# A change to a kernel

A Trainium2 kernel in Tile. Each change is traced through the code before it is run; then its result is given, and at the end why.

## The inputs

From the reference program:

~~~python
D_MODEL = 1024
BATCH = 1
SEQ = 1024
DEPTH = 1
GRID_W = 64
CTX_LEN = 256
D_MIX = D_MODEL
D_SGU = D_MIX // 2
SGU_HEADS = 4
SGU_HEAD_DIM = D_SGU // SGU_HEADS
CHUNK = 128
D_LRU = D_MIX - D_SGU
LRU_HEADS = 8
LRU_HEAD_DIM = D_LRU // LRU_HEADS
CONV_W = 4
CONV_PAD = (1, 2)
RG_C = 8.0
N_EXPERTS = 16
EC_FACTOR = 2
D_EXPERT = 2048
N_MOD = 6
D_IN = 2 * D_SGU + 2 * D_LRU
EPS = 1e-6
kernel_name = "hybrid_sgu_rglru_ecmoe_dit"
_drawn_inputs = setup_inputs
def setup_inputs(seed: int = 0) -> dict:
    key = jax.random.key(seed)
    ks = jax.random.split(key, 32)
    f32 = jnp.float32
    def nrm(k, shape, scale):
        return jax.random.normal(k, shape, f32) * scale
    a0 = jax.random.uniform(ks[20], (DEPTH, 2, D_LRU), f32, 0.9, 0.999)
    p = a0 ** (1.0 / RG_C)
    rg_lam = jnp.log(p) - jnp.log1p(-p)
    return {
        "x": nrm(ks[0], (BATCH, SEQ, D_MODEL), 1.0),
        "c": nrm(ks[1], (BATCH, D_MODEL), 1.0),
        "ctx": nrm(ks[2], (BATCH, CTX_LEN, D_MODEL), 1.0),
        "c_ctx": nrm(ks[3], (D_MODEL,), 1.0),
        "w_mod": nrm(ks[4], (DEPTH, D_MODEL, N_MOD * D_MODEL), 0.5 * D_MODEL ** -0.5),
        "b_mod": nrm(ks[5], (DEPTH, N_MOD * D_MODEL), 0.02),
        "norm1_g": 1.0 + nrm(ks[6], (DEPTH, D_MODEL), 0.02),
        "norm2_g": 1.0 + nrm(ks[7], (DEPTH, D_MODEL), 0.02),
        "w_in": nrm(ks[8], (DEPTH, D_MODEL, D_IN), D_MODEL ** -0.5),
        "sgu_g": 1.0 + nrm(ks[9], (DEPTH, D_SGU), 0.02),
        "sgu_w": nrm(ks[10], (DEPTH, SGU_HEADS, CHUNK, CHUNK), CHUNK ** -0.5),
        "sgu_b": 1.0 + nrm(ks[11], (DEPTH, SGU_HEADS, CHUNK), 0.02),
        "conv_w": nrm(ks[12], (DEPTH, CONV_W, D_LRU), CONV_W ** -0.5),
        "conv_b": nrm(ks[13], (DEPTH, D_LRU), 0.02),
        "rg_wa": nrm(ks[14], (DEPTH, 2, LRU_HEADS, LRU_HEAD_DIM, LRU_HEAD_DIM), LRU_HEAD_DIM ** -0.5),
        "rg_ba": nrm(ks[15], (DEPTH, 2, D_LRU), 0.02),
        "rg_wi": nrm(ks[16], (DEPTH, 2, LRU_HEADS, LRU_HEAD_DIM, LRU_HEAD_DIM), LRU_HEAD_DIM ** -0.5),
        "rg_bi": nrm(ks[17], (DEPTH, 2, D_LRU), 0.02),
        "rg_lam": rg_lam,
        "w_out": nrm(ks[18], (DEPTH, D_MIX, D_MODEL), D_MIX ** -0.5),
        "w_router": nrm(ks[19], (DEPTH, D_MODEL, N_EXPERTS), D_MODEL ** -0.5),
        "w1": nrm(ks[21], (DEPTH, N_EXPERTS, D_MODEL, D_EXPERT), D_MODEL ** -0.5),
        "w3": nrm(ks[22], (DEPTH, N_EXPERTS, D_MODEL, D_EXPERT), D_MODEL ** -0.5),
        "w2": nrm(ks[23], (DEPTH, N_EXPERTS, D_EXPERT, D_MODEL), D_EXPERT ** -0.5),
        "final_g": 1.0 + nrm(ks[24], (D_MODEL,), 0.02),
    }
def setup_inputs(seed=0):
    import zlib
    import numpy as np
    out = dict(_drawn_inputs(seed))
    spreads = {}
    factors = {'norm1_g': 4.958,
     'norm2_g': 8.0,
     'sgu_g': 8.0,
     'sgu_b': 8.0,
     'rg_ba': 8.0,
     'rg_bi': 8.0,
     'final_g': 2.839}
    for name, (base, spread) in spreads.items():
        noise = np.random.default_rng([zlib.crc32(name.encode()), seed]).standard_normal(out[name].shape)
        drawn = base * np.exp(spread * noise) if base else spread * noise
        out[name] = __import__('jax').numpy.asarray(drawn.astype(out[name].dtype))
    for name, factor in factors.items():
        out[name] = (out[name] * factor).astype(out[name].dtype)
    return out
~~~

## The kernel

This version passes the check below. Parts that the changes do not touch are left out, as marked.

~~~python
from contextlib import ExitStack
import concourse.bass as bass
import concourse.tile as tile
from concourse import mybir
from concourse._compat import with_exitstack
F32 = mybir.dt.float32
F32R = mybir.dt.float32r
BF = mybir.dt.bfloat16
I32 = mybir.dt.int32
AF = mybir.ActivationFunctionType
OP = mybir.AluOpType
AX = mybir.AxisListType
S = 1024
D = 1024
CTX = 256
NE = 16
FE = 2048
P = 128
CAP = 128
EPS = 1e-6
RAW = 12
LA = 2
class Two:
    def __init__(self, tiles, n):
        self.tiles, self.n = tiles, n
    def __getitem__(self, ix):
        i = ix[1]
        if isinstance(i, slice):
            h = i.start // self.n
            assert (i.stop - 1) // self.n == h
            i = slice(i.start - h * self.n, i.stop - h * self.n)
        else:
            h, i = divmod(i, self.n)
        return self.tiles[h][(ix[0], i) + tuple(ix[2:])]
@with_exitstack
def hybrid_layer(ctx, tc, x, c, ctxt, c_ctx, w_mod, b_mod, norm1_g, norm2_g, w_in, sgu_g, sgu_w,
# ... lines 37 to 39 left out
    V, A, PE, G = nc.vector, nc.scalar, nc.tensor, nc.gpsimd
    x = x[0]
    ctxt = ctxt[0]
    out = out[0]
    w_mod, w_in, w_out, w_router = w_mod[0], w_in[0], w_out[0], w_router[0]
    w1, w3, w2 = w1[0], w3[0], w2[0]
    con = ctx.enter_context(tc.tile_pool(name="con", bufs=1))
    rawp = ctx.enter_context(tc.tile_pool(name="raw", bufs=RAW))
    psp = ctx.enter_context(tc.tile_pool(name="ps", bufs=8, space=bass.MemoryType.PSUM))
    drp = ctx.enter_context(tc.tile_pool(name="dr", bufs=1, space=bass.MemoryType.DRAM))
    ctx.enter_context(tc.manual_schedule())
    x2d = drp.tile([S, D], F32, name="x2d")
    hx2d = drp.tile([S, D], F32, name="hx2d")
    def bank(shape, name):
        return psp.tile(shape, F32, name=name, tag="bk")
    def raw(shape, dt, name):
        return rawp.tile(shape, dt, name=name, tag="raw")
    def raw2(shape, dt, name):
        n = shape[1] // 2
        return Two([raw([shape[0], n] + shape[2:], dt, name) for _ in range(2)], n)
    units, ready, pieces = [], {}, []
    nsplit, nused = [0], [0]
    def load_next(n=1, queue=nc.sync):
        for _ in range(n):
            which, w, e, u = pieces.pop(0)
            q, h = divmod(u, 2)
            r = 4096 // w.shape[2]
            t = raw([P, 2048], F32, "raw")
            src = w[e, q * P * r:(q + 1) * P * r, :].rearrange("(p k) f -> p (k f)", p=P)
            queue.dma_start(t, src[:, h * 2048:(h + 1) * 2048])
            units.append(((which, e, u), t))
    def plan(which, w, e):
        pieces.extend((which, w, e, u) for u in range(8))
    def load(which, w, e):
        plan(which, w, e)
        while pieces:
            load_next()
    def presplit(n, eng, pool=None):
        while nsplit[0] < min(len(units), n):
            s = units[nsplit[0]][1]
            hi = (pool or sp).tile([P, 2048], F32R, name="hi")
            lo = (pool or sp).tile([P, 2048], F32R, name="lo")
            A.activation(hi, s, AF.Copy)
            eng.tensor_tensor(lo, s, hi, op=OP.subtract)
            ready[nsplit[0]] = (hi, lo)
            nsplit[0] += 1
    def unit(key):
        n = nused[0]
        nused[0] += 1
        assert units[n][0] == key
        presplit(max(n + 1 + LA, min(n + 3 + LA, 8)), V)
        return ready.pop(n)
    plan("1", w1, 0)
    plan("3", w3, 0)
    ph1 = ExitStack()
    wbs, bps, p0s = ExitStack(), ExitStack(), ExitStack()
    wb = wbs.enter_context(tc.tile_pool(name="wb", bufs=2, side="right"))
    bp = bps.enter_context(tc.tile_pool(name="bp", bufs=1, side="right"))
    p0 = p0s.enter_context(tc.tile_pool(name="p0", bufs=1, side="right"))
    prm = p0.tile([72, P], F32, name="prm")
    prm2 = p0.tile([56, P], F32, name="prm2")
# ... lines 101 to 106 left out
    def wblk(n):
        if n // 2 not in wraw:
            t = wb.tile([P, 8, 2 * P], F32, name="wraw")
            col = wcols[n // 2]
            nc.sync.dma_start(t, w_in[:, col:col + 2 * P].rearrange("(k p) f -> p k f", p=P))
            wraw[n // 2] = t
        return wraw[n // 2][:, :, (n % 2) * P:(n % 2 + 1) * P]
    wm0 = {}
    ctx_sb = p0.tile([P, 2, D], F32, name="ctx_sb")
# ... lines 116 to 126 left out
    jp = con.tile([P, P], I32, name="jp")
    G.iota(jp, pattern=[[1, P]], base=0, channel_multiplier=-1)
    ident = con.tile([P, P], F32, name="ident")
    V.tensor_scalar(ident, jp, 0.0, None, op0=OP.is_equal)
    iota_s = con.tile([P, P], F32, name="iota_s")
    G.iota(iota_s, pattern=[[1, P]], base=0, channel_multiplier=0,
           allow_small_or_imprecise_dtypes=True)
    tv = con.tile([P, 8, NE, 2], F32, name="tv")
# ... lines 135 to 144 left out
    ones = con.tile([P, 2], F32, name="ones")
    V.memset(ones, 1.0)
    pos = con.tile([P, 8, NE], F32, name="pos")
    epst = con.tile([P, 1], F32, name="epst")
    V.memset(epst, EPS)
    stat = con.tile([P, 3, 10], F32, name="stat")
    prmT = con.tile([P, P], F32, name="prmT")
    cc = p0.tile([P, 16], F32, name="cc")
    pp = bank([P, P], "pp")
    PE.transpose(pp[:, :16], prm[:16], ident[:16, :16])
    V.tensor_copy(cc, pp[:, :16])
    def rstd(dst, ssq, m, n, gap=lambda: None):
        V.tensor_scalar(m, ssq, 1.0 / n, EPS, op0=OP.mult, op1=OP.add)
        A.activation(dst, m, AF.Ln)
        A.activation(dst, dst, AF.Exp, scale=-0.5)
        gap()
        V.tensor_mul(m, m, dst)
        gap()
        V.tensor_mul(m, m, dst)
        gap()
        V.tensor_scalar(m, m, -0.5, 1.5, op0=OP.mult, op1=OP.add)
        gap()
        V.tensor_mul(dst, dst, m)
    cs = con.tile([P, 8, 2], F32, name="cs")
    sc = p0.tile([P, 16], F32, name="sc")
    A.activation(sc, cc, AF.Exp, scale=-1.0)
    V.tensor_scalar(sc, sc, 1.0, None, op0=OP.add)
# ... lines 172 to 174 left out
    cs4 = p0.tile([P, 8, 4], F32R, name="cs4")
    V.tensor_copy(cs4[:, :, 0:2], cs)
    V.tensor_sub(cs4[:, :, 2:4], cs, cs4[:, :, 0:2])
    mrow = p0.tile([4, 2048], F32, name="mrow")
    junk = p0.tile([P, D], F32, name="junk")
    def row_sq(v, o):
        A.activation(junk, v, AF.Square, accum_out=stat[:, 0, o:o + 1])
    def row_ln(o, n):
        G.tensor_scalar(stat[:, 1, o:o + n], stat[:, 0, o:o + n], 1.0 / D, EPS, op0=OP.mult, op1=OP.add)
        A.activation(stat[:, 2, o:o + n], stat[:, 1, o:o + n], AF.Ln)
        A.activation(stat[:, 2, o:o + n], stat[:, 2, o:o + n], AF.Exp, scale=-0.5)
    def row_nr(o, n):
        m, r = stat[:, 1, o:o + n], stat[:, 2, o:o + n]
        G.tensor_tensor(m, m, r, op=OP.mult)
        G.tensor_tensor(m, m, r, op=OP.mult)
        G.tensor_scalar(m, m, -0.5, 1.5, op0=OP.mult, op1=OP.add)
        G.tensor_tensor(r, r, m, op=OP.mult)
    def row_nrm(v, o):
        V.tensor_scalar(v, v, stat[:, 2, o:o + 1], None, op0=OP.mult)
    lam = prmT[:, 72:80]
    lt = p0.tile([P, 4, 8], F32, name="lt")
    c8 = con.tile([P, 2, 8], F32, name="c8")
# ... lines 197 to 214 left out
    def wsplit(n, eng=V):
        t = wblk(n)
        hi = wb.tile([P, 8, P], F32R, name="wh")
        lo = wb.tile([P, 8, P], F32R, name="wl")
        A.activation(hi, t, AF.Copy)
        eng.tensor_tensor(lo, t, hi, op=OP.subtract)
        return hi, lo
    pm = [bank([4, 512], "pm") for _ in range(4)]
    ctr = []
    def ctx_t(kp):
        p = bank([P, 2, CTX], "tp")
        for j in range(2):
            k = 2 * kp + j
            for t in range(2):
                PE.transpose(p[:, j, t * P:(t + 1) * P], ctx_sb[:, t, k * P:(k + 1) * P], ident)
        ctr.append(p)
    for k in range(8):
        hi = p0.tile([P, 2048], F32R, name="mhi", bufs=2)
        lo = p0.tile([P, 2048], F32R, name="mlo", bufs=2)
        for c0, n_ in (((0, 4),) if k < 7 else ((0, 1), (1, 1), (2, 1), (3, 1))):
            sl = slice(c0 * 512, (c0 + n_) * 512)
            A.activation(hi[:, sl], wm0[k][:, sl], AF.Copy)
# ... lines 237 to 255 left out
    for n in range(4):
        (A.copy if n % 2 else V.tensor_copy)(mrow[:, n * 512:(n + 1) * 512], pm[n])
    w_ = [wsplit(0), wsplit(1, G)]
    pt = bank([P, 16, 4], "pmt")
    for j in range(16):
        PE.transpose(pt[:, j], mrow[:, j * P:(j + 1) * P], ident[:4, :4])
    ctx_t(3)
    modc = con.tile([P, 16, 2], F32, name="modc")
    V.tensor_tensor(modc, pt[:, :, 0:2], prmT[:, 16:32].unsqueeze(2).to_broadcast([P, 16, 2]), op=OP.add)
    V.tensor_tensor(modc, pt[:, :, 2:4], modc, op=OP.add)
    A1 = con.tile([P, 8, 2], F32, name="A1")
    V.scalar_tensor_tensor(A1, modc[:, 8:16, :], 1.0,
# ... lines 268 to 274 left out
    NR = 6
    ring0 = p0.tile([P, NR, 512], F32, name="mt")
    later, nring = [], [0]
    def drain(n):
        while len(later) > n:
            later.pop(0)()
    def modsplit(srcs, k, s, hi, lo):
        w = 512 // len(srcs)
        n = nring[0]
        t = ring0[:, n % NR]
        for j, src in enumerate(srcs):
            d, sc_, sh_ = t[:, j * w:(j + 1) * w], A1[:, k + j, s:s + 1], sh1[:, k + j, s:s + 1]
            if n in (8, 9, 10, 11, 15, 19):
                A.activation(d, src, AF.Identity, bias=sh_, scale=sc_)
            else:
                V.tensor_scalar(d, src, sc_, sh_, op0=OP.mult, op1=OP.add)
        A.activation(hi, t, AF.Copy)
        if n % 4 == 1 and n > 3:
            G.tensor_tensor(lo, t, hi, op=OP.subtract)
        else:
            later.append(lambda: V.tensor_sub(lo, t, hi))
        nring[0] += 1
        drain(1)
    def cm_mm(p, w, act):
        for k in range(8):
            PE.matmul(p, w[0][:, k], act[0][:, k], start=(k == 0), stop=False)
            PE.matmul(p, w[1][:, k], act[0][:, k], start=False, stop=False)
            PE.matmul(p, w[0][:, k], act[1][:, k], start=False, stop=(k == 7))
    XX, XBT, GS, UU = {}, {}, {}, {}
    mcol = con.tile([P, 4, 8], F32, name="mcol")
    todo = [(g, k) for g in (0, 2, 1, 3) for k in range(8)]
    nload, ndone = [0], [0]
    def mod_load():
        n = nload[0]
        if n < len(todo):
            g, k = todo[n]
            nc.sync.dma_start(ring[:, n % 3], w_mod[k * P:(k + 1) * P, (2 + g) * D:(3 + g) * D])
            nload[0] += 1
    def mod_rows(cnt=1):
        for _ in range(cnt):
            n = ndone[0]
            k = todo[n][1]
            macc, row = ring[:, 3], ring[:, n % 3]
            if k == 0:
                V.tensor_scalar(macc, row, cs[:, k, 0:1], None, op0=OP.mult)
            else:
                V.scalar_tensor_tensor(macc, row, cs[:, k, 0:1], macc, op0=OP.mult, op1=OP.add)
            ndone[0] += 1
            mod_load()
    def mod_cols():
        g = todo[ndone[0] - 1][0]
        p = bank([P, 8, 2], "pm")
        for j in range(8):
            PE.matmul(p[:, j], ring[:, 3, j * P:(j + 1) * P], ones, start=True, stop=True)
        V.tensor_tensor(mcol[:, g], p[:, :, 0], prmT[:, 32 + 8 * g:40 + 8 * g], op=OP.add)
    def xx_mm(b, part, w):
        p = bank([P, 512], "px")
        if part == 0:
            p = p[:, :CTX]
        cm_mm(p, w, (hcT, hxT.get(0), hxT.get(1))[part])
        XX[b, part] = p
    xp = [bank([P, 2, CTX], "px")]
    XX[0, 0], XX[1, 0] = xp[0][:, 0], xp[0][:, 1]
    for hf in range(2):
        hxT[hf] = (raw2([P, 8, 512], F32R, "hxh"), raw2([P, 8, 512], F32R, "hxl"))
    tsrc = {}
    def t_step(u):
        if u < 4:
            tsrc[u] = ctr[u]
            return
        hf, k = divmod(u - 4, 8)
        tsrc[u] = bank([P, 512], "tp")
        for t in range(4):
            PE.transpose(tsrc[u][:, t * P:(t + 1) * P], xh[hf][:, t, k * P:(k + 1) * P], ident)
    def m_step(u):
        p = tsrc.pop(u)
        if u < 4:
            modsplit([p[:, 0], p[:, 1]], 2 * u, 1, hcT[0][:, 2 * u:2 * u + 2].rearrange("p a b -> p (a b)"),
                     hcT[1][:, 2 * u:2 * u + 2].rearrange("p a b -> p (a b)"))
        else:
            hf, k = divmod(u - 4, 8)
            modsplit([p], k, 0, hxT[hf][0][:, k], hxT[hf][1][:, k])
# ... lines 357 to 369 left out
    def sq(t):
        row_sq(xh[t // 4][:, t % 4], t)
    def nrm(*ts):
        for t in ts:
            row_nrm(xh[t // 4][:, t % 4], t)
    def ln(o, n):
        row_ln(o, n)
        row_nr(o, n)
    def lam_all():
        pp = bank([P, 56], "pp")
        PE.transpose(pp, prm2, ident[:56, :56])
        V.tensor_copy(prmT[:, 72:], pp)
        lam_consts()
# ... lines 383 to 385 left out
    after = {1: lambda: (sq(2), sq(3), nrm(0, 1)), 2: lambda: ln(2, 2), 3: lambda: nrm(2, 3),
             4: lambda: sq(4), 5: lambda: sq(5), 6: lambda: sq(6), 7: lambda: (sq(7), ln(4, 4)),
             8: lambda: nrm(4), 9: lambda: (nrm(5), lam_all()), 10: lambda: nrm(6), 11: lambda: nrm(7)}
    done = [0, 0]
    def x_steps(*upto):
        for n in range(2):
            while done[n] <= upto[n]:
                x_step(done[n], n)
                done[n] += 1
# ... lines 395 to 404 left out
    pu = ph1.enter_context(tc.tile_pool(name="pu", bufs=1))
    uT = pu.tile([P, 4, S], F32, name="uT")
    hs = raw2([P, 4, S], F32, "hs")
    gts = ExitStack()
    gp = gts.enter_context(tc.tile_pool(name="gp", bufs=1, side="right"))
    gwh = gp.tile([P, 4, P], F32R, name="gwh")
    gwl = gp.tile([P, 4, P], F32R, name="gwl")
    G.memset(gwh.bitcast(F32), 0.0)
    G.memset(gwl.bitcast(F32), 0.0)
    XB = CTX + S
    gwr = {}
    def load_gw(b):
        t = gp.tile([P, 2, 2, 64], F32, name="gwr", bufs=2)
        for ty, src in enumerate((rg_wa, rg_wi)):
            for hh in range(2):
                nc.sync.dma_start(t[hh * 64:(hh + 1) * 64, ty], src[0, :, 2 * b + hh].rearrange("d i j -> i d j"))
        gwr[b] = t
    def conv(b, part):
        p = XX.pop((b, part))
        if part == 0:
            XBT[b] = gp.tile([P, XB], F32, name="xb", bufs=2)
# ... lines 426 to 430 left out
        def cw(j):
            return prmT[:, 104 + 4 * j + b:105 + 4 * j + b]
        A.activation(dst, p, AF.Identity, bias=prmT[:, 120 + b:121 + b], scale=cw(1))
# ... lines 434 to 439 left out
    XS = {}
    def xb_split(b):
        xb = XBT[b]
        xbh = bp.tile([P, XB], F32R, name="xbh", tag="bh")
        xbl = bp.tile([P, XB], F32R, name="xbl", tag="bl")
        A.activation(xbh, xb, AF.Copy)
        V.tensor_sub(xbl, xb, xbh)
        XS[b] = (xbh, xbl)
    def gw_split(b):
        gr_ = gwr.pop(b)
        for hh in range(2):
            pr_ = slice(hh * 64, (hh + 1) * 64)
            s_ = gr_[pr_].rearrange("p a c j -> p (a c) j")
            A.activation(gwh[pr_, :, pr_], s_, AF.Copy)
            V.tensor_sub(gwl[pr_, :, pr_], s_, gwh[pr_, :, pr_])
    def gates_a(b):
        xb = XBT.pop(b)
        xbh, xbl = XS.pop(b)
        r = gp.tile([P, 2, XB], F32, name="gr")
        i = gp.tile([P, 2, XB], F32, name="gi")
        t = gp.tile([P, 2, XB], F32, name="gt")
        def mm(p, m, s0, n):
            PE.matmul(p, gwh[:, m], xbh[:, s0:s0 + n], start=True, stop=False)
            PE.matmul(p, gwl[:, m], xbh[:, s0:s0 + n], start=False, stop=False)
            PE.matmul(p, gwh[:, m], xbl[:, s0:s0 + n], start=False, stop=True)
# ... lines 465 to 478 left out
        for dr in range(2):
            j = 4 * dr + b
            q = bp.tile([P, XB], F32, name="gq", tag="bh")
# ... lines 482 to 485 left out
    def gates_sqrt(b):
        t = GS[b][2]
        if b < 3:
            gw_split(b + 1)
        A.activation(t[:, 0], t[:, 0], AF.Sqrt)
        if b < 3:
            xb_split(b + 1)
        A.activation(t[:, 1], t[:, 1], AF.Sqrt)
    def gates_b(b):
        r, i, t = GS.pop(b)
        for dr in range(2):
            V.tensor_mul(i[:, dr], i[:, dr], t[:, dr])
            o, a, d = i[:, dr], r[:, dr], i[:, dr]
            if dr:
                o, a, d = o[:, ::-1], a[:, ::-1], d[:, ::-1]
            V.tensor_tensor_scan(o, a, d, 0.0, op0=OP.mult, op1=OP.add)
        V.tensor_add(hs[:, b], i[:, 0, CTX:], i[:, 1, :S])
    def cm_block(n, w):
        UU[n] = [bank([P, 512], "pu") for _ in range(2)]
        for hf in range(2):
            cm_mm(UU[n][hf], w, hxT[hf])
    def u_evac(b):
        p = UU.pop(4 + b)
        for hf in range(2):
            A.activation(uT[:, b, hf * 512:(hf + 1) * 512], p[hf], AF.Copy)
    def load_wv(h):
        t = wb.tile([P, 8, 2 * P], F32, name="wvr", tag="wraw")
        nc.sync.dma_start(t, w_in[:, 512 + h * 256:768 + h * 256].rearrange("(k p) f -> p k f", p=P))
        return t
# ... lines 515 to 564 left out
    pr = ph1.enter_context(tc.tile_pool(name="pr", bufs=1))
    recT = [pr.tile([P, 4, S], F32R, name=n) for n in ("rech", "recl")]
    wvs = ExitStack()
    wvp = wvs.enter_context(tc.tile_pool(name="wvp", bufs=1, side="right"))
    wv = {}
    def split_wv(h, t):
        if h == 0:
            hi = wvp.tile([P, 8, 2 * P], F32R, name="wvh")
            lo = wvp.tile([P, 8, 2 * P], F32R, name="wvl")
# ... lines 574 to 577 left out
        else:
            wv[h] = []
            for k in range(0, 8, 4):
                hi = wb.tile([P, 4, 2 * P], F32R, name="wvh1", tag="wh")
                lo = wb.tile([P, 4, 2 * P], F32R, name="wvl1", tag="wl")
# ... lines 583 to 585 left out
    GG = {}
    def g_gelu(b, hf):
        t = pr.tile([P, 512], F32, name="gg", bufs=2)
        A.activation(t, UU[8 + b][hf], AF.Gelu_apprx_tanh)
        (V if hf else G).tensor_tensor(t, t, hs[:, b, hf * 512:(hf + 1) * 512], op=OP.mult)
        GG[b, hf] = t
    def g_split(b, hf):
        t = GG.pop((b, hf))
        sl = slice(hf * 512, (hf + 1) * 512)
        A.activation(recT[0][:, b, sl], t, AF.Copy)
        V.tensor_sub(recT[1][:, b, sl], t, recT[0][:, b, sl])
    def g_evac(*bs, rows=0):
        hv = [(b, hf) for b in bs for hf in (1, 0)]
        for n, (b, hf) in enumerate(hv):
            if n > 1:
                g_split(*hv[n - 2])
            g_gelu(b, hf)
            mod_rows(rows)
        g_split(*hv[-2])
        g_split(*hv[-1])
    def row_bcast(dst, col):
        for h in range(2):
            p = bank([P, 512], "rb")
            for j in range(4):
                PE.transpose(p[:, j * P:(j + 1) * P],
                             col[:, 4 * h + j:4 * h + j + 1].to_broadcast([P, P]), ident)
            A.activation(dst[h] if isinstance(dst, list) else dst[:, h * 512:(h + 1) * 512], p, AF.Copy)
# ... lines 613 to 615 left out
    g1row = [wvp.tile([P, 512], F32, name=f"g1row{n}") for n in range(2)]
# ... lines 617 to 620 left out
    pv = ph1.enter_context(tc.tile_pool(name="pv", bufs=1))
    vst = pv.tile([P, 3, 32], F32, name="vst")
    PV = {}
    def v_mm(t, h):
        if h == 0:
            PV[t] = bank([P, 512], "pv")
        hi, lo = hxT[t // 4]
        ts = slice((t % 4) * P, (t % 4 + 1) * P)
        o = PV[t][:, h * 256:(h + 1) * 256]
        for k in range(8):
            wh, wl = wv[h][k]
            PE.matmul(o, hi[:, k, ts], wh, start=(k == 0), stop=False)
            PE.matmul(o, hi[:, k, ts], wl, start=False, stop=False)
            PE.matmul(o, lo[:, k, ts], wh, start=False, stop=(k == 7))
    def v_evac(t):
        p = PV.pop(t)
        A.activation(gv[:, t], p, AF.Gelu_apprx_tanh)
        junk = psp.tile([P, 512], F32, name="junk2", tag="bk")
        for h in range(4):
            A.activation(junk[:, h * P:(h + 1) * P], gv[:, t, h * P:(h + 1) * P], AF.Square,
                         accum_out=vst[:, 0, 4 * t + h:4 * t + h + 1])
    def v_norm(h):
        rstd(vst[:, 2, 16 * h:16 * h + 16], vst[:, 0, 16 * h:16 * h + 16], vst[:, 1, 16 * h:16 * h + 16], P)
        for t in range(4 * h, 4 * h + 4):
            g3 = gv[:, t].rearrange("p (h c) -> p h c", h=4)
            V.tensor_tensor(g3, g3, vst[:, 2, 4 * t:4 * t + 4].unsqueeze(2).to_broadcast([P, 4, P]),
                            op=OP.mult)
    SPA = {}
    def spatial_mm(t):
        SPA[t] = p = bank([P, 4, P], "ss")
        for h in range(4):
            PE.matmul(p[:, h], gv[:, t, h * P:(h + 1) * P], wsT[:, h], start=True, stop=True)
    def spatial_ew(t, eng=None):
        p = SPA.pop(t)
        for h in range(4):
            V.scalar_tensor_tensor(gv[:, t, h * P:(h + 1) * P], p[:, h], prmT[:, 124 + h:125 + h],
                                   brow[:, h], op0=OP.mult, op1=OP.add)
        (eng or G).tensor_tensor(uT[:, :, t * P:(t + 1) * P], uT[:, :, t * P:(t + 1) * P],
                        gv[:, t].rearrange("p (h c) -> p h c", h=4), op=OP.mult)
    YH = {}
    def y_split(t):
        yh = pe_.tile([P, 4, P], F32R, name="yh", bufs=2)
        yl = pe_.tile([P, 4, P], F32R, name="yl", bufs=2)
        A.activation(yh, uT[:, :, t * P:(t + 1) * P], AF.Copy)
        (G if t else V).tensor_tensor(yl, uT[:, :, t * P:(t + 1) * P], yh, op=OP.subtract)
        YH[t] = (yh, yl)
    wo = {}
    def load_wo(h):
        return [(k, load_wo2(h, k)) for k in (0, 2)]
    def load_wo2(h, k):
        t = wb.tile([P, 2, D], F32, name="wor", tag="wraw")
        nc.sync.dma_start(t, w_out[h * 512 + k * P:h * 512 + (k + 2) * P].rearrange("(k p) f -> p k f", p=P))
        return t
    def scale_wo(h, ts):
        for k, t in ts:
            for n in range(2):
                v = t[:, :, n * 512:(n + 1) * 512]
                G.tensor_tensor(v, v, g1row[n][:, None, :].to_broadcast([P, 2, 512]), op=OP.mult)
    def split_wo(h, ts):
        wo[h] = (raw2([P, 4, D], F32R, "woh"), raw2([P, 4, D], F32R, "wol"))
        hi, lo = wo[h]
        for k0, t in ts:
            for k in range(2):
                A.activation(hi[:, k0 + k], t[:, k], AF.Copy)
                V.tensor_sub(lo[:, k0 + k], t[:, k], hi[:, k0 + k])
    wsr = wb.tile([P, 4, P], F32, name="wsr", tag="wraw")
# ... lines 687 to 696 left out
    wsT, brow = [pr.tile([P, 512], F32, name="gg", bufs=2).rearrange("p (h q) -> p h q", h=4) for _ in range(2)]
    nc.sync.dma_start(brow.rearrange("p a b -> p (a b)"),
                      bass.AP(tensor=sgu_b.tensor, offset=sgu_b.offset, ap=[[0, P], [1, 512]]))
    p = bank([P, 4, P], "ws")
    for h in range(4):
# ... lines 702 to 730 left out
    split_wo(0, wor0)
    wvs.close()
    wbs.close()
    pes = ExitStack()
    pe_ = pes.enter_context(tc.tile_pool(name="pe", bufs=1, side="right"))
    y_split(0)
# ... lines 737 to 740 left out
    A2 = pe_.tile([P, D], F32, name="A2row")
    SH2 = pe_.tile([P, D], F32, name="SH2row")
    a2c = pe_.tile([P, 8], F32, name="a2c")
    wr = pe_.tile([P, 8, NE], F32, name="wr")
# ... lines 745 to 747 left out
    def x_load(t):
        XR[t] = pe_.tile([P, D], F32, name="xr", bufs=2)
        nc.sync.dma_start(XR[t], x[t * P:(t + 1) * P])
    x_load(0)
    x_load(1)
    load_next(2)
    affs = tv[:, :, :, 1]
    ss = pe_.tile([P, 8, 8], F32, name="ss8")
    groups = ((0,), (1, 2), (3, 4), (5,), (6,), (7,))
    WS, SS = [[pe_.tile([P, 64], F32, name=f"{c_}{i}") for i in range(2)] for c_ in "WS"]
    for w in WS:
        G.memset(w, 0.0)
    WS, SS = [[v_[i % 2][:64 * len(g_)] for i, g_ in enumerate(groups)] for v_ in (WS, SS)]
    tri = pe_.tile([P, P], BF, name="tri")
    V.tensor_scalar(tri, jp, 0.0, None, op0=OP.is_gt)
    oneb = pe_.tile([P, P], BF, name="oneb")
    G.memset(oneb, 1.0)
    pre = [pe_.tile([P, 2, 12, NE], BF, name=f"pre{i}") for i in range(4)]
    for v in pre:
        G.memset(v, 0.0)
    def out_mm(t, h, ks=range(4), ns=(0, 1)):
        ts = slice(t * P, (t + 1) * P)
        if t not in PW:
            PW[t] = [bank([P, 512], "pw") for _ in range(2)]
        yh, yl = (recT[0][:, :, ts], recT[1][:, :, ts]) if h else YH[t]
        pw = PW[t]
        wh, wl = wo[h]
        for k in ks:
# ... lines 776 to 780 left out
            for n in ns:
                PE.matmul(pw[n], yl[:, k], wh[:, k, n * 512:(n + 1) * 512], start=False, stop=en)
    fills = []
    fills2, done2 = [], [0]
    def fill(n=1):
        for _ in range(n):
            if fills and not callable(fills[0]) and done2[0] >= fills[0]:
                fills.pop(0)
            if fills and callable(fills[0]):
                fills.pop(0)()
            if fills2:
                fills2.pop(0)()
                done2[0] += 1
    def wait2():
        fills.append(done2[0] + len(fills2))
    def res_add(t, n):
        xr = XR[t][:, n * 512:(n + 1) * 512]
        V.tensor_add(xr, PW[t][n], xr)
    def qkp(v, q0, nq):
        return v[:, q0 * 256:(q0 + nq) * 256].rearrange("t (q k p) -> t q p k", q=nq, k=2)
    def qpk(v, q0, nq):
        return v[:, q0 * 256:(q0 + nq) * 256].rearrange("t (q p k) -> t q p k", q=nq, k=2)
    def scaled(dst, v, q0, nq):
        G.tensor_tensor(qkp(dst, q0, nq), qpk(v, q0, nq), qpk(A2, q0, nq), op=OP.mult)
    def norm2_a(t):
        xr = XR[t]
        for n in range(2):
            res_add(t, n)
        TM[t] = pe_.tile([P, D], F32, name="tm")
        scaled(TM[t], xr, 0, 4)
        nc.sync.dma_start(x2d[t * P:(t + 1) * P], xr)
        H2[t] = pe_.tile([P, D], F32, name="hx2", bufs=2)
        A.activation(H2[t], xr, AF.Square, accum_out=ss[:, t, 0:1])
    def norm2_b(t):
        hx2 = H2[t]
        tm = TM.pop(t)
        rstd(ss[:, t, 1:2], ss[:, t, 0:1], ss[:, t, 2:3], D, fill)
        fill()
        V.scalar_tensor_tensor(hx2, tm, ss[:, t, 1:2], SH2, op0=OP.mult, op1=OP.add)
        nc.sync.dma_start(hx2d[t * P:(t + 1) * P], hx2)
    HT, PL = {}, {}
    def router_t(t, hs=(0, 1)):
        hx2 = H2[t]
        if t not in HT:
            HT[t] = pe_.tile([P, 8, P], F32, name="hxT2")
        for h in hs:
            p = bank([P, 4, P], "ht")
            for k in range(4):
                PE.transpose(p[:, k], hx2[:, (4 * h + k) * P:(4 * h + k + 1) * P], ident)
            A.activation(HT[t][:, 4 * h:4 * h + 4], p, AF.Copy)
    def router_mm(t):
        hT = HT.pop(t)
        PL[t] = pl = bank([P, NE], "pl")
        for k in range(8):
            PE.matmul(pl, hT[:, k], wr[:, k], start=(k == 0), stop=(k == 7))
    def router_sm(t):
        pl = PL.pop(t)
        V.tensor_reduce(ss[:, t, 4:5], pl, axis=AX.X, op=OP.max, negate=True)
        ex = pe_.tile([P, NE], F32, name="ex", bufs=2)
        A.activation(ex, pl, AF.Exp, bias=ss[:, t, 4:5], accum_out=ss[:, t, 5:6])
        fill()
        V.reciprocal(ss[:, t, 6:7], ss[:, t, 5:6])
        fill()
        V.tensor_scalar(affs[:, t], ex, ss[:, t, 6:7], None, op0=OP.mult)
    def router_w(t):
        pt = bank([NE, P], "pt")
        PE.transpose(pt, affs[:, t], ident)
        i = [t in g_ for g_ in groups].index(True)
        w, st = WS[i], 32 * len(groups[i])
        o = 32 * (t - groups[i][0])
        for h in range(2):
            A.activation(w[o + st * h:o + st * h + NE], pt[:, h * 64:(h + 1) * 64], AF.Copy)
    def bt(n, f):
        nm = "bt" if f is fills else "bt2"
        return pe_.tile([n, CAP], F32, name=nm, bufs=3)
    def q_bitonic(n, v, dst, f=fills):
        h = CAP // 2
        while h:
            o = dst if h == 1 else bt(n, f)
            def step(o=o, v=v, h=h):
                a = v.rearrange("p (n two h) -> p n two h", two=2, h=h)
                b = o.rearrange("p (n two h) -> p n two h", two=2, h=h)
                V.tensor_tensor(b[:, :, 0], a[:, :, 0], a[:, :, 1], op=OP.max)
                V.tensor_tensor(b[:, :, 1], a[:, :, 0], a[:, :, 1], op=OP.min)
            f.append(step)
            v = o
            h //= 2
    def q_sort(i, dst, f=fills):
        s, w = SS[i], WS[i]
        n = s.shape[0] // 2
        for r in range(0, 64, 8):
            f.append(lambda r=r: V.max(s[:, r:r + 8], w))
            if r + 8 < 64:
                f.append(lambda r=r: V.match_replace(w, s[:, r:r + 8], w, -1.0))
        c_ = pe_.tile([n, CAP], F32, name="bc" if f is fills else "bc2")
        def join():
            V.tensor_copy(c_[:, 64:][:, ::-1], s[n:])
            V.tensor_copy(c_[:, :64], s[:n])
        f.append(join)
        q_bitonic(n, c_, dst, f)
    def q_fold(s, dst):
        z = pe_.tile([32, CAP], F32, name="bz")
        m = bt(32, fills)
        fills.append(lambda: V.tensor_copy(z[:, ::-1], s[32:64]))
        fills.append(lambda: V.tensor_tensor(m, s[:32], z, op=OP.max))
        q_bitonic(32, m, dst)
    def q_merge(a, b, dst, f=fills):
        m = bt(32, f)
        f.append(lambda: V.tensor_tensor(m, a, b[:, ::-1], op=OP.max))
        q_bitonic(32, m, dst, f)
    LP = pe_.tile([64, CAP], F32, name="LP")
    LS = [pe_.tile([32, CAP], F32, name=f"LS{i}") for i in range(2)]
    L1, L3, L4, L5 = [pe_.tile([32, CAP], F32, name=f"L{i}") for i in (1, 3, 4, 5)]
# ... lines 894 to 900 left out
    tm = pe_.tile([P, D], F32, name="tm")
    row_bcast(tm, mcol[:, 1])
    V.tensor_copy(qkp(SH2, 0, 4), qpk(tm, 0, 4))
    fgc = con.tile([P, 8], F32, name="fgc")
    fgr = pe_.tile([8, P], F32, name="fgr", tag="bc")
# ... lines 906 to 941 left out
    xr, hx2, tm = XR[7], pe_.tile([P, D], F32, name="hx2", bufs=2), pe_.tile([P, D], F32, name="tm")
# ... lines 943 to 971 left out
    fill(1)
    ph1.close()
    tvr = ctx.enter_context(tc.tile_pool(name="tvp", bufs=1)).tile([P, 8, NE, 4], F32R, name="tvr")
    sp = ctx.enter_context(tc.tile_pool(name="sp", bufs=LA + 1))
# ... lines 976 to 987 left out
    for h in range(2):
        sl = slice(h * 512, (h + 1) * 512)
        V.scalar_tensor_tensor(hx2[:, sl], tm[:, sl], rs, SH2[:, sl], op0=OP.mult, op1=OP.add)
        router_t(7, (h,))
    nc.sync.dma_start(hx2d[7 * P:], hx2)
    load_next(2)
    presplit(1, G)
    router_mm(7)
    fill(12)
    router_sm(7)
    router_w(7)
    A.activation(tvr[:, :, :, 1], affs, AF.Copy)
    for i in (0, 3):
        A.activation(tvr[:, :, :, i], tv[:, :, :, 0], AF.Copy)
    assert not fills
    q_sort(5, L5)
    while fills or fills2:
        fill()
    presplit(2, G)
    m = bt(32, fills)
    V.tensor_tensor(m, LS[0], L5[:, ::-1], op=OP.max)
    T = pe_.tile([32, 1], F32, name="T")
    V.tensor_reduce(T, m, axis=AX.X, op=OP.min)
    V.tensor_sub(tvr[:, :, :, 2], affs, tvr[:, :, :, 1])
    pb = bank([P, 32], "pb")
    PE.transpose(pb, T.to_broadcast([32, P]), ident[:32, :32])
    tbb = pb[:, None, :NE].to_broadcast([P, 8, NE])
    ge = pe_.tile([P, 2, 8, NE], F32, name="ge")
    V.tensor_tensor(pre[0][:, 0, 4:], affs, tbb, op=OP.is_gt)
    V.tensor_tensor(pre[0][:, 1, 4:], affs, tbb, op=OP.is_equal)
    for i in range(3):
        V.tensor_add(pre[i + 1][:, :, 4:], pre[i][:, :, 4:], pre[i][:, :, 4 - 2 ** i:12 - 2 ** i])
# ... lines 1020 to 1025 left out
    PE.matmul(pq, oneb, pre[3][:, 0, 11:12].to_broadcast([P, 8, NE]), start=False, stop=True)
    gt, eq = ge[:, 0], ge[:, 1]
    FAR = 4096.0
    V.scalar_tensor_tensor(gt, pg, -FAR, pre[0][:, 0, 4:], op0=OP.add, op1=OP.mult)
    V.scalar_tensor_tensor(eq, pq, -FAR, pre[0][:, 1, 4:], op0=OP.add, op1=OP.mult)
    V.scalar_tensor_tensor(pos, gt, FAR, eq, op0=OP.add, op1=OP.add)
    presplit(3, G)
    pes.close()
    mp = ctx.enter_context(tc.tile_pool(name="mp", bufs=1))
    sxs = ExitStack()
    sx = sxs.enter_context(tc.tile_pool(name="sx", bufs=2))
    xe, ix, xT, sg, hT = {}, {}, {}, {}, {}
    OH = {}
    def route_oh(e):
        oh = mp.tile([P, 8, P], F32R, name="oh", tag="xe", bufs=2)
        V.tensor_tensor(oh, iota_s[:, None, :].to_broadcast([P, 8, P]),
                        pos[:, :, e:e + 1].to_broadcast([P, 8, P]), op=OP.is_equal)
        OH[e] = oh
    def route(e):
        oh = OH.pop(e)
        p = bank([P, 4], "pr")
        for t in range(8):
            PE.matmul(p, oh[:, t], tvr[:, t, e, :], start=(t == 0), stop=(t == 7))
        i = mp.tile([P, 1], I32, name="ix", bufs=4)
        g = mp.tile([P, 1], F32, name="gate", bufs=4)
        V.tensor_copy(i, p[:, 0:1])
        V.tensor_reduce(g, p[:, 1:3], axis=AX.X, op=OP.add)
        if e == NE - 1:
            V.tensor_copy(ixf, p[:, 0:1])
        ix[e] = (i, g)
        xe[e] = mp.tile([P, D], F32, name="xe", bufs=2)
        G.indirect_dma_start(out=xe[e], out_offset=None, in_=hx2d,
                             in_offset=bass.IndirectOffsetOnAxis(ap=i[:, :1], axis=0))
    def transpose_x(e):
        pool = mb if e % 2 else mp
        hi = pool.tile([P, 8, P], F32R, name="xth")
        lo = pool.tile([P, 8, P], F32R, name="xtl")
        for h in range(2):
            p = bank([P, 4, P], "xp")
            for k in range(4):
                PE.transpose(p[:, k], xe[e][:, (4 * h + k) * P:(4 * h + k + 1) * P], ident)
            A.activation(hi[:, 4 * h:4 * h + 4], p, AF.Copy)
            V.tensor_sub(lo[:, 4 * h:4 * h + 4], p, hi[:, 4 * h:4 * h + 4])
        xT[e] = (hi, lo)
    def up(which, e, mid):
        pt = [bank([P, 512], "h" + which) for _ in range(4)]
        hi, lo = xT[e]
        for k in range(8):
            wh, wl = unit((which, e, k))
            for bs in (((0, 1), (2, 3)) if k == 0 else ((0, 1, 2, 3),)):
                for b in bs:
                    PE.matmul(pt[b], hi[:, k], wh[:, b * 512:(b + 1) * 512], start=(k == 0), stop=False)
                for b in bs:
                    PE.matmul(pt[b], hi[:, k], wl[:, b * 512:(b + 1) * 512], start=False, stop=False)
                for b in bs:
                    PE.matmul(pt[b], lo[:, k], wh[:, b * 512:(b + 1) * 512], start=False, stop=(k == 7))
            if k in mid:
                mid[k]()
        return pt
    def silu(e, pt):
        sg[e] = []
        for b in range(4):
            s = mb.tile([P, 4, P], F32, name="sg", bufs=4)
            A.activation(s.rearrange("t j p -> t p j"), pt[b].rearrange("t (p j) -> t p j", j=4), AF.Silu)
            sg[e].append(s)
    def hidden(e, pt):
        for b in range(4):
            s = sg[e][b]
            V.tensor_mul(s, s, pt[b].rearrange("t (p j) -> t j p", j=4))
    def transpose_h(e, bs):
        for b in bs:
            p = bank([P, 4, P], "hp")
            for j in range(4):
                PE.transpose(p[:, j], sg[e][b][:, j], ident)
            hi = mb.tile([P, 4, P], F32R, name="hth", bufs=4)
            lo = mb.tile([P, 4, P], F32R, name="htl", bufs=4)
            A.activation(hi, p, AF.Copy)
            V.tensor_sub(lo, p, hi)
            hT[e, b] = (hi, lo)
    def down(e, mid={}):
        pt = [bank([P, 512], "ye") for _ in range(2)]
        for u in range(8):
            wh, wl = unit(("2", e, u))
            hi, lo = hT[e, u // 2]
            for j2 in range(2):
                j = (u % 2) * 2 + j2
                st_, en = (u == 0 and j2 == 0), (u == 7 and j2 == 1)
                for n in range(2):
                    PE.matmul(pt[n], hi[:, j], wh[:, j2 * 1024 + n * 512:j2 * 1024 + n * 512 + 512],
                              start=st_, stop=False)
                for n in range(2):
                    PE.matmul(pt[n], hi[:, j], wl[:, j2 * 1024 + n * 512:j2 * 1024 + n * 512 + 512],
                              start=False, stop=False)
                for n in range(2):
                    PE.matmul(pt[n], lo[:, j], wh[:, j2 * 1024 + n * 512:j2 * 1024 + n * 512 + 512],
                              start=False, stop=en)
            if u in mid:
                mid[u]()
        ye = mb.tile([P, D], F32, name="ye")
        i, g = ix[e]
        for n in range(2):
            V.scalar_tensor_tensor(ye[:, n * 512:(n + 1) * 512], pt[n], g, g2row[:, n * 512:(n + 1) * 512],
                                   op0=OP.mult, op1=OP.mult)
        if e + 1 < NE:
            G.indirect_dma_start(out=x2d, out_offset=bass.IndirectOffsetOnAxis(ap=i[:, :1], axis=0),
                                 in_=ye, in_offset=None, compute_op=OP.add)
        return ye
    load_next(2)
    route_oh(0)
    route(0)
    load_next(1, G)
    while pieces:
        load_next()
    presplit(4, V, sx)
    route_oh(1)
    presplit(5, V, sx)
    g2row = mp.tile([P, D], F32, name="g2row")
    row_bcast(g2row, mcol[:, 3])
    transpose_x(0)
    p1 = up("1", 0, {1: lambda: route(1)})
    sxs.close()
    mb = ctx.enter_context(tc.tile_pool(name="mb", bufs=1))
    silu(0, p1)
    ixf = mp.tile([P, 1], F32, name="ixf")
    for e in range(NE):
# ... lines 1151 to 1162 left out
        if nxt:
            mid[2] = lambda: transpose_x(e + 1)
        if e + 2 < NE:
            mid[3] = lambda: route_oh(e + 2)
            mid[6] = lambda: route(e + 2)
        if nxt:
            hidden(e, up("3", e, mid))
            p1 = up("1", e + 1, {2: lambda: transpose_h(e, (0, 1)), 4: lambda: transpose_h(e, (2, 3))})
            silu(e + 1, p1)
            if e + 2 < NE:
                down(e)
        else:
            A.preload_act_table_set("sqrt_and_others")
            iw = mp.tile([P, S], F32, name="iw", tag="xe", bufs=2)
            G.iota(iw, pattern=[[1, S]], base=0, channel_multiplier=0, allow_small_or_imprecise_dtypes=True)
            ohT = mp.tile([P, S], F32R, name="ohT", tag="xth")
            V.tensor_scalar(ohT, iw, ixf, None, op0=OP.is_equal)
            fg = mp.tile([P, D], F32, name="fg", tag="xe", bufs=2)
            row_bcast(fg, fgc)
            hidden(e, up("3", e, mid))
            down(e - 1, {u: lambda b=b: transpose_h(e, (b,)) for b, u in enumerate((1, 3, 5, 7))})
    xf = [raw2([P, 4, D], F32, "xf") for _ in range(2)]
    fs = mp.tile([P, 3, 8], F32, name="fs")
    for q in range(4):
        nc.sync.dma_start(xf[q // 2][:, q % 2 * 2:q % 2 * 2 + 2],
                          x2d[q * 256:(q + 1) * 256].rearrange("(t p) d -> p t d", p=P))
    ye = down(NE - 1)
    yh = mb.tile([P, D], F32R, name="yh", tag="xth")
    yl = mb.tile([P, D], F32R, name="yl", tag="xtl")
# ... lines 1192 to 1195 left out
    FP, XS = {}, {}
    def spread(t, add):
        v = xf[t // 4][:, t % 4]
        FP[t] = [bank([P, 512], "fp") for _ in range(2)]
        for n in range(2):
            sl = slice(n * 512, (n + 1) * 512)
            p = FP[t][n]
            if add:
                PE.matmul(p, ident, v[:, sl], start=True, stop=False)
            PE.matmul(p, ohT[:, t * P:(t + 1) * P], yh[:, sl], start=not add, stop=False)
            PE.matmul(p, ohT[:, t * P:(t + 1) * P], yl[:, sl], start=False, stop=True)
        if add:
            XS[t] = FP[t]
    def residual(t):
        v = xf[t // 4][:, t % 4]
        for n in range(2):
            V.tensor_add(v[:, n * 512:(n + 1) * 512], v[:, n * 512:(n + 1) * 512], FP[t][n])
        XS[t] = [v]
    fo = {}
    def square(t):
        if t not in fo:
            fo[t] = raw([P, 2, D], F32, "fo")
        w = D // len(XS[t])
        for n, v in enumerate(XS[t]):
            A.activation(fo[t][:, 1, n * w:(n + 1) * w], v, AF.Square, accum_out=fs[:, n, t:t + 1])
        m = epst
        if len(XS[t]) > 1:
            m = fs[:, 0, t:t + 1]
            A.activation(m, m, AF.Identity, bias=epst, scale=1.0 / D)
        A.activation(fs[:, 2, t:t + 1], fs[:, len(XS[t]) - 1, t:t + 1], AF.Sqrt, bias=m, scale=1.0 / D)
    GM = set()
    def gains(t):
        fo[t] = raw([P, 2, D], F32, "fo")
        G.tensor_tensor(fo[t][:, 0], XS[t][0], fg, op=OP.mult)
        GM.add(t)
    def finish(t):
        o, r = fo[t][:, 0], fs[:, 2, t:t + 1]
        V.reciprocal(r, r)
        w = D // len(XS[t])
        for n, v in enumerate(XS[t]):
            sl = slice(n * w, (n + 1) * w)
            if t in GM:
                V.tensor_scalar(o, o, r, None, op0=OP.mult)
            else:
                V.scalar_tensor_tensor(o[:, sl], v, r, fg[:, sl], op0=OP.mult, op1=OP.mult)
        nc.sync.dma_start(out[t * P:(t + 1) * P], o)
# ... lines 1242 to 1271 left out
_INS = ['x', 'c', 'ctx', 'c_ctx', 'w_mod', 'b_mod', 'norm1_g', 'norm2_g', 'w_in', 'sgu_g', 'sgu_w',
        'sgu_b', 'conv_w', 'conv_b', 'rg_wa', 'rg_ba', 'rg_wi', 'rg_bi', 'rg_lam', 'w_out', 'w_router',
        'w1', 'w3', 'w2', 'final_g']
_OUTS = [((1, 1024, 1024), 'float32')]
def kernel(**inputs):
# ... lines 1277 to 1283 left out
    for name in _INS:
        a = _np.ascontiguousarray(inputs[name])
        arrays[f"in_{name}_dram"] = a
        args.append(nc.dram_tensor(f"in_{name}_dram", a.shape, _mybir.dt.from_np(a.dtype),
                                   kind="ExternalInput").ap())
    for i, (shape, dtype) in enumerate(_OUTS):
        dt = _mybir.dt.from_np(_np.dtype(dtype))
        args.append(nc.dram_tensor(f"out_{i}_dram", shape, dt, kind="ExternalOutput").ap())
# ... lines 1292 to 1294 left out
    got = tuple(r.results[0][f"out_{i}_dram"] for i in range(len(_OUTS)))
    return got[0]
~~~

## The check

Each version is built for the chip and then run in the instruction-level simulator with its race detector on. The run must end, and the outputs must be finite and agree with the reference within bounds. A version can fail by a data race, a semaphore race, a deadlock, NaN or inf, wrong values, a read of memory that it has not written, or a refusal by the build. The simulator fills memory that was never written with NaN and refuses most reads of bytes that still belong to an earlier tile. Tile gives a tile its slot at its first write; tiles of one tag take their slots in the order in which the code first writes them, while other ready work may be reordered; a deadlock over slots is found when the kernel is built.

## Change 1, to the kernel above

~~~diff
--- before.py
+++ after.py
@@ -45,13 +45,15 @@
     w1, w3, w2 = w1[0], w3[0], w2[0]
     con = ctx.enter_context(tc.tile_pool(name="con", bufs=1))
     rawp = ctx.enter_context(tc.tile_pool(name="raw", bufs=RAW))
-    psp = ctx.enter_context(tc.tile_pool(name="ps", bufs=8, space=bass.MemoryType.PSUM))
+    pss = ExitStack()
+    psp = pss.enter_context(tc.tile_pool(name="ps", bufs=8, space=bass.MemoryType.PSUM))
     drp = ctx.enter_context(tc.tile_pool(name="dr", bufs=1, space=bass.MemoryType.DRAM))
     ctx.enter_context(tc.manual_schedule())
     x2d = drp.tile([S, D], F32, name="x2d")
     hx2d = drp.tile([S, D], F32, name="hx2d")
-    def bank(shape, name):
-        return psp.tile(shape, F32, name=name, tag="bk")
+    banks = [psp, psp]
+    def bank(shape, name, small=0):
+        return banks[small].tile(shape, F32, name=name, tag="bk")
     def raw(shape, dt, name):
         return rawp.tile(shape, dt, name=name, tag="raw")
     def raw2(shape, dt, name):
@@ -991,7 +993,7 @@
         router_t(7, (h,))
     nc.sync.dma_start(hx2d[7 * P:], hx2)
     load_next(2)
-    presplit(1, G)
+    presplit(1, V)
     router_mm(7)
     fill(12)
     router_sm(7)
@@ -1001,14 +1003,13 @@
         A.activation(tvr[:, :, :, i], tv[:, :, :, 0], AF.Copy)
     assert not fills
     q_sort(5, L5)
+    fills.insert(8, lambda: V.tensor_sub(tvr[:, :, :, 2], affs, tvr[:, :, :, 1]))
     while fills or fills2:
         fill()
-    presplit(2, G)
     m = bt(32, fills)
     V.tensor_tensor(m, LS[0], L5[:, ::-1], op=OP.max)
     T = pe_.tile([32, 1], F32, name="T")
     V.tensor_reduce(T, m, axis=AX.X, op=OP.min)
-    V.tensor_sub(tvr[:, :, :, 2], affs, tvr[:, :, :, 1])
     pb = bank([P, 32], "pb")
     PE.transpose(pb, T.to_broadcast([32, P]), ident[:32, :32])
     tbb = pb[:, None, :NE].to_broadcast([P, 8, NE])
@@ -1029,7 +1030,6 @@
     V.scalar_tensor_tensor(gt, pg, -FAR, pre[0][:, 0, 4:], op0=OP.add, op1=OP.mult)
     V.scalar_tensor_tensor(eq, pq, -FAR, pre[0][:, 1, 4:], op0=OP.add, op1=OP.mult)
     V.scalar_tensor_tensor(pos, gt, FAR, eq, op0=OP.add, op1=OP.add)
-    presplit(3, G)
     pes.close()
     mp = ctx.enter_context(tc.tile_pool(name="mp", bufs=1))
     sxs = ExitStack()
@@ -1043,7 +1043,7 @@
         OH[e] = oh
     def route(e):
         oh = OH.pop(e)
-        p = bank([P, 4], "pr")
+        p = bank([P, 4], "pr", 1)
         for t in range(8):
             PE.matmul(p, oh[:, t], tvr[:, t, e, :], start=(t == 0), stop=(t == 7))
         i = mp.tile([P, 1], I32, name="ix", bufs=4)
@@ -1061,7 +1061,7 @@
         hi = pool.tile([P, 8, P], F32R, name="xth")
         lo = pool.tile([P, 8, P], F32R, name="xtl")
         for h in range(2):
-            p = bank([P, 4, P], "xp")
+            p = bank([P, 4, P], "xp", 1)
             for k in range(4):
                 PE.transpose(p[:, k], xe[e][:, (4 * h + k) * P:(4 * h + k + 1) * P], ident)
             A.activation(hi[:, 4 * h:4 * h + 4], p, AF.Copy)
@@ -1082,19 +1082,20 @@
             if k in mid:
                 mid[k]()
         return pt
+    def silu1(e, pt, b):
+        s = mb.tile([P, 4, P], F32, name="sg", bufs=4)
+        A.activation(s.rearrange("t j p -> t p j"), pt[b].rearrange("t (p j) -> t p j", j=4), AF.Silu)
+        sg.setdefault(e, []).append(s)
     def silu(e, pt):
-        sg[e] = []
         for b in range(4):
-            s = mb.tile([P, 4, P], F32, name="sg", bufs=4)
-            A.activation(s.rearrange("t j p -> t p j"), pt[b].rearrange("t (p j) -> t p j", j=4), AF.Silu)
-            sg[e].append(s)
+            silu1(e, pt, b)
     def hidden(e, pt):
         for b in range(4):
             s = sg[e][b]
             V.tensor_mul(s, s, pt[b].rearrange("t (p j) -> t j p", j=4))
     def transpose_h(e, bs):
         for b in bs:
-            p = bank([P, 4, P], "hp")
+            p = bank([P, 4, P], "hp", 1)
             for j in range(4):
                 PE.transpose(p[:, j], sg[e][b][:, j], ident)
             hi = mb.tile([P, 4, P], F32R, name="hth", bufs=4)
@@ -1136,9 +1137,14 @@
     load_next(1, G)
     while pieces:
         load_next()
+    presplit(3, V)
+    route_oh(1)
     presplit(4, V, sx)
-    route_oh(1)
     presplit(5, V, sx)
+    pss.close()
+    for i, n in enumerate((6, 2)):
+        banks[i] = ctx.enter_context(tc.tile_pool(name=f"ps{n}", bufs=n, space=bass.MemoryType.PSUM,
+                                                  reuse_waits="tile"))
     g2row = mp.tile([P, D], F32, name="g2row")
     row_bcast(g2row, mcol[:, 3])
     transpose_x(0)
@@ -1168,9 +1174,10 @@
         if nxt:
             hidden(e, up("3", e, mid))
             p1 = up("1", e + 1, {2: lambda: transpose_h(e, (0, 1)), 4: lambda: transpose_h(e, (2, 3))})
-            silu(e + 1, p1)
             if e + 2 < NE:
-                down(e)
+                down(e, {u: lambda b=b: silu1(e + 1, p1, b) for b, u in enumerate((0, 2, 4, 6))})
+            else:
+                silu(e + 1, p1)
         else:
             A.preload_act_table_set("sqrt_and_others")
             iw = mp.tile([P, S], F32, name="iw", tag="xe", bufs=2)
~~~

### Trace

1. Hunks in order.
 - `pss = ExitStack()` now owns `psp` (8 banks). `bank` picks from `banks = [psp, psp]` with a new argument `small`.
 - `presplit(1, G)` becomes `presplit(1, V)`: one subtract moves from GpSimd to VectorE.
 - The `tvr[..., 2]` subtract moves into `fills` at index 8. `presplit(2, G)` is removed.
 - `presplit(3, G)` before `pes.close()` is removed.
 - "pr", "xp" and "hp" banks take `small=1`.
 - `silu1` is split out of `silu`, with `sg` filled by `setdefault`.
 - `presplit(3, V)` and `route_oh(1)` come after the loads. Then `pss.close()` and two pools of 6 and 2 banks.
 - In the expert loop, `silu(e + 1, p1)` is spread over `down(e)` at u = 0, 2, 4, 6, except when there is no `down(e)`.

2. Names of the banks. Does any code after `pss.close()` still allocate from `psp`? The printed direct use is `junk = psp.tile(...)` in `v_evac`, which belongs to phase one. `bank` looks up `banks[small]` at call time, so `row_bcast`, `up`, `down` and `spread` get the 6-bank pool. `pb` is read for the last time through `tbb`, and `pg` and `pq` in the `pos` lines. "pr" of `route(0)` is read by `V.tensor_copy(i, ...)` and the reduce, both written before the close. No printed line reads an old bank tile later. PSUM totals 6 + 2 = 8 banks of 2 KiB, which is all of it, and the old pool is closed first. `psp` is the only PSUM pool then open, so its own space is left in nesting order.

3. Handover of banks. The first writes are the `row_bcast(g2row, ...)` transposes, then "xp" and "h1". Could one land in a bank whose old reader is still running? `reuse_waits="tile"` asks for waits per old tile. Old readers such as the `scalar_tensor_tensor` on `pg` and `pq` are issued on VectorE earlier, and none depends on the new tiles, so such waits can be met. The exact working of that argument is builder behaviour and stays a residual risk.

4. The moved subtract. `assert not fills` holds, then `q_sort(5, L5)` appends 8 `V.max` and 7 `match_replace` alternately, the join, and 7 bitonic steps: 23 entries. Index 8 is inside the list and the inserted entry is callable, so `fill` pops it. It reads `affs`, whose last part comes from `router_sm(7)`, and `tvr[:, :, :, 1]`, written by `A.activation(tvr[:, :, :, 1], affs, AF.Copy)`. Both precede the loop. The first reader of column 2 is `route(0)`. The `while fills or fills2` loop empties the list before that. It touches neither `WS[5]` nor `SS[5]`, so the sort is unaffected.

5. Split slots. `sp` has 3 slots for each of hi and lo, `sx` has 2.
 - Index 0: `presplit(1, V)` in `sp`.
 - Indices 1, 2: `presplit(3, V)` in `sp`.
 - Index 3: `presplit(4, V, sx)`; index 4: `presplit(5, V, sx)`.
 - In `up("1", 0)`, k=0 asks for max(3, 5) = 5, nothing new. k=1 asks for 6: index 5 takes the slot of index 0, whose matmuls at k=0 are already issued. k=2 takes the slot of index 1, k=3 that of index 2.
 - k=6 asks for 9: index 8 takes the slot of index 5, used at k=5.
 `sxs.close()` follows all uses of indices 3 and 4. The tiles get the same pools as before.

6. Do later splits starve the loads? There are 16 pieces for expert 0 and 12 raw slots, so at least four loads need a slot freed by a split. With all twelve slots holding units, unit 12 gets the slot freed by split 0. Unit 13 waits for split 1, now written after `while pieces: load_next()`. The wait stands on the sync queue. Is there a path from that blocked queue back to split 1? Split 1 needs only unit 1, loaded among the first units; ScalarE and VectorE before it need at most `route(0)`, which needs `tvr`, `pos` and `oh`, all on chip. The gather needs `hx2d`, whose last store `nc.sync.dma_start(hx2d[7 * P:], hx2)` precedes the loads on sync. No path returns. In the old text unit 15 waited in the same way for split 3. Even if `load_next(1, G)` had to wait on GpSimd, the splits now use ScalarE and VectorE only, so no cycle closes there.

7. `route_oh(1)`: tag "xe" has 2 slots, taken by oh0, then xe0. oh1 takes the slot of oh0, released by the eight matmuls of `route(0)`. Its order against `presplit(4)` closes no cycle, since `route_oh(1)` waits only for the matmuls of `route(0)`, which need no split.

8. The 6-bank pool through the loop.
 - Start: `row_bcast` 2, both read by ScalarE copies; `up("1", 0)` takes 4; `silu(0, p1)` frees them.
 - e=0: `up("3", 0)` takes 4. `up("1", 1)` takes 4 more: 2 are free, 2 wait for `hidden(0)`, whose multiplies precede the next VectorE work and need only finished "h3" banks.
 - `down(0)`: "ye" takes 2 while p1 holds 4, exactly 6. The "ye" pair needs banks freed by `hidden(0)`, already issued.
 - After u=6 all four `silu1` have been issued. `up("3", 1)` then takes the 4 banks of p1 while "ye" may still be held.
 - e=7 repeats this. e=14 has no `down(14)`, so `silu(15, p1)` runs at once.
 - e=15: `row_bcast(fg, fgc)` takes 2, `up("3", 15)` 4, `hidden` frees them, `down(14)` takes 2, later `down(15)` takes 2.
 The count never needs a seventh bank to make progress.

9. The 2-bank pool. "xp" is read by a ScalarE copy and a VectorE subtract before the next use two tiles on. "pr" is read by VectorE right after its matmuls, for e=15 also by `ixf`. "hp" is read by copy and subtract. Each reader is issued beside its bank and depends on nothing later. A matmul output of [P, 4] or [P, 512] fits one bank.

10. `silu1` data. Tag "sg" has 4 slots. `silu1(e + 1, p1, b)` overwrites the slot of `sg[e][b]`, last read by `transpose_h(e, (0, 1))` at k=2 and `(2, 3)` at k=4 of `up("1", e + 1)`, earlier on PE; `hidden(e)` is earlier still. The lambda binds `b`; `e` and `p1` are read while `down(e)` is running, before either changes. `setdefault` appends b = 0, 1, 2, 3 in order, and each expert key is filled once. `hidden(e + 1)` comes after all four. Accumulation groups of "ye" and p1 lie in different banks, so the `first_mm` clearing that the Trainium skill's PSUM page describes, per bank and quadrant, cannot cross them; p1 groups are closed at k=7.

11. Tail. `spread` takes 2 banks a row tile from the pool of 6 instead of 8. The order of `spread`, `square` and `finish` is in the omitted lines 1242 to 1271. Printed consumers of one tile need only that tile's banks, so a wait on PE alone is harmless; a longer hold cannot be excluded or asserted. The expert loop's lines 1151 to 1162 are also unseen.

12. Engines. `presplit(1, V)` reads and writes SBUF on VectorE, the form already used by `unit`. ScalarE reads PSUM in `silu1` with the same access pattern as before.

13. Weighing. No certain fault was found. The riskiest new access is the 6-bank pool with p1 (4) live during `down(e)` (2), closed by the `silu1` calls at u = 0, 2, 4, 6 ahead of `up("3", e + 1)`. After it come the bank handover and the unseen tail order with 6 banks; if anything fails it would be a slot deadlock. The forecast is that the version passes.

Verdict before the run: it passes the check (chance of passing: 83 in 100).

### Result

The version passed the check. It also gave the right result on a Trainium2 chip.

## Why change 1 passed

A near version deadlocked:

~~~text
DeadlockException: Deadlock detected!
Tile hi_3917 (needed by I-3919, InstActivation from kernel.py::84) is waiting for a slot of tag 'hi' (without tag= or offset=, a tile's tag is its name) of pool 'sx' (bufs=2); all of that tag's slots are held by hi_3909, hi_3913.
Tile raw_3907 (needed by I-3908, InstDMACopy from kernel.py::71) is waiting for a slot of tag 'raw' (without tag= or offset=, a tile's tag is its name) of pool 'raw' (bufs=12); all of that tag's slots are held by raw_3309, raw_3564, raw_3566, raw_3568, raw_3570, raw_3677, raw_3679, raw_3722, raw_3724, raw_3882, raw_3884, raw_3905.
[cut]
~~~

From that version to this one:

~~~diff
--- before.py
+++ after.py
@@ -1138,6 +1138,7 @@
     while pieces:
         load_next()
+    presplit(3, V)
+    route_oh(1)
     presplit(4, V, sx)
-    route_oh(1)
     presplit(5, V, sx)
     pss.close()
~~~

The version could most easily have broken in the early weight splits. `presplit(1, V)` puts split 0 in `sp` (`bufs=LA + 1`, so three slots). With both middle calls removed, splits 1 and 2 still need a home that is not `sx`, which has `bufs=2`.

The added `presplit(3, V)` runs without a pool argument and places them in `sp`, filling it. `presplit(4, V, sx)` and `presplit(5, V, sx)` then put exactly splits 3 and 4 in `sx`.

The near version lacks that line. Its `presplit(4, V, sx)` puts splits 1, 2 and 3 in `sx`. The message shows this: `hi_3917` waits while `hi_3909` and `hi_3913` hold both slots. Those tiles are released only by the matmuls of `up("1", 0, ...)`, written later. The code before them needs ScalarE, whose blocked copy is I-3919 and on which `transpose_x(0)` also depends. The waiting load `raw_3907` is likely a consequence: all twelve `raw` slots are held, and splits free them.

The rule, stated by the message, is that a tile waits for a slot of its tag in its pool. The counts come from the code. The move of `route_oh(1)` alone was not run.

The trace in hindsight. The forecast was right. Step 5 decided it: indices 1 and 2 in `sp`, indices 3 and 4 in `sx`, as the code gives. Step 6 follows the `raw` side, and the twelve held slots in the message agree with its counts. Step 13 names the 6-bank pool as the riskiest access; the near run shows the split placement was at least as delicate. The result settles the doubts of steps 2, 3 and 11 on the handover of banks, `reuse_waits="tile"` and the left-out tail, which rested on unseen lines or builder behaviour. The chip run also gave the right result.

To carry over. When calls that fill a ring up to a cumulative count are removed or merged, recount which entries the next call creates and in which pool, and compare that with the pool's `bufs` before the first release.
